# A change to a kernel

A Trainium2 kernel in Tile. Each change is traced through the code before it is run; then its result is given, and at the end why.

## The inputs

From the reference program:

~~~python
D_MODEL = 1024
BATCH = 1
SEQ = 2048
DEPTH = 1
DEC_BATCH = 8
DEC_SEQ = 4
PAST_LEN = 16384
PAGE_SIZE = 128
D_MIX = D_MODEL
D_RWKV = D_MIX // 2
D_POOL = D_MIX - D_RWKV
HEAD_SIZE = 64
N_HEADS = D_RWKV // HEAD_SIZE
D_DECAY_LORA = 64
D_AAA_LORA = 64
POOL_WINDOWS = (2, 4, 8, 16)
N_POOL_GROUPS = len(POOL_WINDOWS)
POOL_GROUP = D_POOL // N_POOL_GROUPS
POOL_BUF = max(POOL_WINDOWS) - 1
D_SHIFT = 3 * D_RWKV + D_DECAY_LORA + D_AAA_LORA
D_IN = D_SHIFT + D_RWKV + 2 * D_POOL
NORM_EPS = 1e-6
GN_EPS = 64e-5
L2_EPS = 1e-12
kernel_name = "hymba_rwkv7_pool_decode_step"
_drawn_inputs = setup_inputs
def setup_inputs(seed: int = 0) -> dict:
    key = jax.random.key(seed)
    ks = jax.random.split(key, 24)
    n = jax.random.normal
    L = DEPTH
    return {
        "x_prompt": n(ks[0], (BATCH, SEQ, D_MODEL), jnp.float32),
        "x_sample": n(ks[1], (DEC_BATCH, DEC_SEQ, D_MODEL), jnp.float32),
        "state_shift": n(ks[2], (L, DEC_BATCH, D_SHIFT), jnp.float32),
        "state_wkv": 0.3 * n(ks[3], (L, DEC_BATCH, N_HEADS, HEAD_SIZE, HEAD_SIZE), jnp.float32),
        "state_pool": n(ks[4], (L, DEC_BATCH, POOL_BUF, D_POOL), jnp.float32),
        "norm_w": 1.0 + 0.05 * n(ks[5], (L, D_MODEL), jnp.float32),
        "w_in": n(ks[6], (L, D_MODEL, D_IN), jnp.float32) * D_MODEL ** -0.5,
        "mu_shift": jax.random.uniform(ks[7], (L, D_SHIFT), jnp.float32),
        "w_decay_b": 0.1 * n(ks[8], (L, D_DECAY_LORA, D_RWKV), jnp.float32) * D_DECAY_LORA ** -0.5,
        "w0": n(ks[9], (L, D_RWKV), jnp.float32),
        "w_aaa_b": 0.5 * n(ks[10], (L, D_AAA_LORA, D_RWKV), jnp.float32) * D_AAA_LORA ** -0.5,
        "a0": 0.1 * n(ks[11], (L, D_RWKV), jnp.float32),
        "k_k": 0.85 + 0.1 * n(ks[12], (L, D_RWKV), jnp.float32),
        "k_a": 1.0 + 0.1 * n(ks[13], (L, D_RWKV), jnp.float32),
        "r_k": 0.1 * n(ks[14], (L, N_HEADS, HEAD_SIZE), jnp.float32),
        "gn_w": 1.0 + 0.05 * n(ks[15], (L, D_RWKV), jnp.float32),
        "gn_b": 0.02 * n(ks[16], (L, D_RWKV), jnp.float32),
        "pool_w": n(ks[17], (L, N_POOL_GROUPS, POOL_GROUP, POOL_GROUP), jnp.float32) * POOL_GROUP ** -0.5,
        "pool_scale": 0.5 + 0.1 * n(ks[18], (L, D_POOL), jnp.float32),
        "w_out": n(ks[19], (L, D_MIX, D_MODEL), jnp.float32) * D_MIX ** -0.5,
        "norm_f": 1.0 + 0.05 * n(ks[20], (D_MODEL,), jnp.float32),
    }
def setup_inputs(seed=0):
    import zlib
    import numpy as np
    out = dict(_drawn_inputs(seed))
    spreads = {}
    factors = {'w_decay_b': 4.87, 'gn_w': 3.021, 'gn_b': 7.329}
    for name, (base, spread) in spreads.items():
        noise = np.random.default_rng([zlib.crc32(name.encode()), seed]).standard_normal(out[name].shape)
        drawn = base * np.exp(spread * noise) if base else spread * noise
        out[name] = __import__('jax').numpy.asarray(drawn.astype(out[name].dtype))
    for name, factor in factors.items():
        out[name] = (out[name] * factor).astype(out[name].dtype)
    return out
~~~

## The kernel

This version passes the check below. Parts that the changes do not touch are left out, as marked.

~~~python
import math
from contextlib import ExitStack
import concourse.bass as bass
import concourse.tile as tile
from concourse import mybir
from concourse.masks import make_identity
from concourse._compat import with_exitstack
F32 = mybir.dt.float32
F32R = mybir.dt.float32r
I32 = mybir.dt.int32
AF = mybir.ActivationFunctionType
ALU = mybir.AluOpType
P = 128
T = 2048
D = 1024
G = 512
NG = T // G
KC = D // P
NPAIR = 4
CH = 64
NCH = G // CH
# ... lines 22 to 28 left out
NS = SB * ST
XB = 12
MU, NW, W0, A0, KK, KA, RK, GW, GB, PSC, NPAR = 0, 13, 21, 25, 29, 33, 37, 41, 45, 49, 53
def rsqrt_newton(nc, pool, out, v, shape, nm, iters=3):
# ... lines 33 to 37 left out
    for _ in range(iters):
# ... lines 39 to 42 left out
def tile_trunk(ctx, tc, xT, xtok, xsT, xstok, par, w_in, wlora, pool_w, w_out, norm_f, st_shift, st_wkv, st_pool,
               y_p, y_s, nsh_p, nwkv_p, npool_p, nsh_s, nwkv_s, npool_s):
    nc = tc.nc
    V, A, PE, GP = nc.vector, nc.scalar, nc.tensor, nc.gpsimd
    mult, add, sub = ALU.mult, ALU.add, ALU.subtract
    cp = ctx.enter_context(tc.tile_pool(name="cp", bufs=1))
    sb = ctx.enter_context(tc.tile_pool(name="sb", bufs=2))
    ps = ctx.enter_context(tc.tile_pool(name="ps", bufs=1, space=bass.MemoryType.PSUM))
    dr = ctx.enter_context(tc.tile_pool(name="dr", bufs=2, space=bass.MemoryType.DRAM))
    do = ctx.enter_context(tc.tile_pool(name="do", bufs=1, space=bass.MemoryType.DRAM))
    def bank(tag, name, bufs, shape=(P, 512)):
        return ps.tile(list(shape), F32, tag=tag, name=name, bufs=bufs)
    ident = cp.tile([P, P], F32, tag="ident", name="ident")
    make_identity(nc, ident)
    ones = cp.tile([P, P], F32, tag="ones", name="ones")
    GP.memset(ones, 1.0)
    bones = cp.tile([P, P], F32, tag="bones", name="bones")
# ... lines 60 to 65 stand in the diff
    dmask = cp.tile([P, 8, 32], F32, tag="dmask", name="dmask")
    GP.memset(dmask, 0.0)
    dm2 = dmask.rearrange("p m t -> p (m t)")
    for q in range(4):
        GP.memset(dm2[32 * q:32 * q + 32, q::36], 1.0)
    cinv = cp.tile([P, 16], F32, tag="cinv", name="cinv")
    for t in range(16):
        GP.memset(cinv[:, t:t + 1], 1.0 / (t + 1))
    pr = cp.tile([P, NPAR], F32, tag="pr", name="pr")
    nc.sync.dma_start(pr, par)
    om = cp.tile([P, 13], F32, tag="om", name="om")
    V.tensor_scalar(out=om, in0=pr[:, MU:MU + 13], scalar1=-1.0, scalar2=1.0, op0=mult, op1=add)
    h0 = cp.tile([P, 8], F32, tag="h0", name="h0")
    V.tensor_scalar(out=h0, in0=pr[:, W0:W0 + 8], scalar1=0.5, scalar2=None, op0=mult)
    nkk = cp.tile([P, 4], F32, tag="nkk", name="nkk")
    V.tensor_scalar(out=nkk, in0=pr[:, KK:KK + 4], scalar1=-0.5, scalar2=None, op0=mult)
    hka = cp.tile([P, 4], F32, tag="hka", name="hka")
    V.tensor_scalar(out=hka, in0=pr[:, KA:KA + 4], scalar1=0.5, scalar2=None, op0=mult)
    oka = cp.tile([P, 4], F32, tag="oka", name="oka")
    V.tensor_scalar(out=oka, in0=pr[:, KA:KA + 4], scalar1=-0.5, scalar2=1.0, op0=mult, op1=add)
    lw = sb.tile([P, 512], F32, tag="t1", name="lw")
    nc.sync.dma_start(lw, wlora[0])
    lwx = sb.tile([P, 512], F32, tag="t1", name="lwx")
    nc.sync.dma_start(lwx, wlora[1])
    lwh = cp.tile([P, 2, 512], F32R, tag="lwh", name="lwh")
    A.activation(lwh[0:64, 0, :], lw[0:64], AF.Copy)
    A.activation(lwh[64:128, 0, :], lwx[64:128], AF.Copy)
    A.activation(lwh[0:64, 1, :], lwx[0:64], AF.Copy)
    A.activation(lwh[64:128, 1, :], lw[64:128], AF.Copy)
    lwl = cp.tile([P, 512], F32R, tag="lwl", name="lwl")
    V.tensor_tensor(out=lwl[0:64], in0=lw[0:64], in1=lwh[0:64, 0, :].bitcast(F32), op=sub)
    V.tensor_tensor(out=lwl[64:128], in0=lw[64:128], in1=lwh[64:128, 1, :].bitcast(F32), op=sub)
    pw = cp.tile([P, 4, P], F32, tag="pw", name="pw")
    nc.sync.dma_start(pw, pool_w)
    carry = cp.tile([P, 13], F32, tag="carry", name="carry")
    V.memset(carry, 0.0)
    pcarry = cp.tile([P, 4, 15], F32, tag="pcarry", name="pcarry")
    V.memset(pcarry, 0.0)
    sst = cp.tile([P, NPAIR, 2, CH], F32, tag="sst", name="sst")
    V.memset(sst[64:128], 0.0)
    lam2 = []
    for i in range(2):
        l = cp.tile([P, NCH, CH + 1], F32, tag=f"lam{i}", name=f"lam{i}")
# ... lines 109 to 111 left out
    spr = cp.tile([P, NM, NS], F32, tag="spr", name="spr")
# ... lines 113 to 115 left out
        V.tensor_tensor(out=sm[:n, :k], in0=ss[:n, :k, 0], in1=ss[:n, :k, 1], op=add)
        V.tensor_scalar(out=sm[:n, :k], in0=sm[:n, :k], scalar1=1.0 / D, scalar2=NORM_EPS, op0=mult, op1=add)
        rsqrt_newton(nc, sb, rs[:n, :k], sm[:n, :k], [n, k], nm)
        return rs
    def sumsq(x, out, nm):
        j = sb.tile([P, 512], mybir.dt.bfloat16, tag="tmp", name=f"junk_{nm}", bufs=3)
        A.activation(j[:x.shape[0]], x, AF.Square, accum_out=out)
    def split_x(kc, x_kc, rb, hi, lo, nm):
        xn = sb.tile([P, 512], F32, tag="xn", name=f"xn_{nm}_{kc}")
        n = x_kc.shape[-1]
        V.scalar_tensor_tensor(out=xn[:, :n], in0=x_kc, scalar=pr[:, NW + kc:NW + kc + 1], in1=rb, op0=mult, op1=mult)
        xv = xn[:, :n]
        if len(hi.shape) == 3:
            xv = xv.rearrange("p (a b) -> p a b", a=2)
        A.activation(hi, xv, AF.Copy)
        V.tensor_tensor(out=lo, in0=xv, in1=hi.bitcast(F32), op=sub)
    def bcast_rows(rs, cols, n, nm):
        rb = bank("mm", f"rb_{nm}", 2)
        for i in range(cols):
            dg = sb.tile([P, P], F32, tag="sn", name=f"dg_{nm}_{i}")
            V.tensor_scalar(out=dg[:n, :n], in0=ident[:n, :n], scalar1=rs[:n, i:i + 1], scalar2=None, op0=mult)
            PE.matmul(rb[:, i * n:(i + 1) * n], ones[:n, :], dg[:n, :n], start=True, stop=True)
        rbs = sb.tile([P, cols * n], F32, tag=f"rbs{cols}", name=f"rbs_{nm}", bufs=1)
        A.activation(rbs, rb[:, :cols * n], AF.Copy)
        return rbs
    def stats(g, ret):
# ... lines 142 to 154 left out
        if g == NG - 1:
            yield
            ret["rbs"] = yield from one(xstok, NS, 1, "s")
            ret["sxr"] = sb.tile([P, KC, NS], F32, tag="sxr", name="sxr", bufs=1)
            nc.sync.dma_start(ret["sxr"], xsT)
    def prep_x(g, st, xs, kcs):
        last = g == NG - 1
        n = G + NS if last else G
        for kc in kcs:
            xr = sb.tile([P, 512], F32, tag="xr", name=f"xr_{g}_{kc}")
            nc.sync.dma_start(xr, xT[kc, :, g * G:(g + 1) * G])
            hi = sb.tile([P, n], F32R, tag="xh", name=f"xh_{g}_{kc}", bufs=XB)
            lo = sb.tile([P, n], F32R, tag="xl", name=f"xl_{g}_{kc}", bufs=XB)
            halves = lambda t: t.rearrange("p (a b) -> p a b", a=2)
            tok = (lambda t: halves(t)[:, :, 0:256]) if last else (lambda t: t)
            split_x(kc, xr, st["rb"], tok(hi), tok(lo), f"g{g}")
            if last:
                split_x(kc, st["sxr"][:, kc, :], st["rbs"], halves(hi)[:, :, 256:272], halves(lo)[:, :, 256:272], "s")
            xs.append((hi, lo))
            yield
    def proj(g, m, xs):
        raw = sb.tile([P, KC, P], F32, tag="wr", name=f"wr_{g}_{m}")
        nc.sync.dma_start(raw, w_in[m])
        hi = sb.tile([P, KC, P], F32R, tag="wh", name=f"wh_{g}_{m}")
        lo = sb.tile([P, KC, P], F32R, tag="wl", name=f"wl_{g}_{m}")
        A.activation(hi, raw, AF.Copy)
        V.tensor_tensor(out=lo, in0=raw, in1=hi.bitcast(F32), op=sub)
        last = g == NG - 1
        segs = []
        w = 272 if last else 512
        for s in range(2 if last else 1):
            pp = bank("pp", f"pp_{g}_{m}_{s}", 2)
            c = slice(s * w, (s + 1) * w)
            for kc in range(KC):
# ... lines 189 to 195 stand in the diff
                A.activation(spr[:, m, 16 * s:16 * s + 16], pp[:, 256:272], AF.Copy)
                segs.append((pp, 256 * s, 256))
            else:
                segs.append((pp, 0, G))
        return segs
    def shift(g, m, segs, tag, bufs=2):
        t1 = sb.tile([P, 512], F32, tag="t1", name=f"t1_{g}_{m}")
        o = sb.tile([P, 512], F32, tag=tag, name=f"{tag}_{g}_{m}", bufs=bufs)
        mu = pr[:, MU + m:MU + m + 1]
        for pp, a, n in segs:
            e = a + n
            A.activation(t1[:, a:e], pp[:, :n], AF.Identity, scale=om[:, m:m + 1])
            V.scalar_tensor_tensor(out=o[:, a + 1:e], in0=pp[:, 0:n - 1], scalar=mu, in1=t1[:, a + 1:e],
                                   op0=mult, op1=add)
            V.scalar_tensor_tensor(out=o[:, a:a + 1], in0=carry[:, m:m + 1], scalar=mu, in1=t1[:, a:a + 1],
                                   op0=mult, op1=add)
            V.tensor_copy(carry[:, m:m + 1], pp[:, n - 1:n])
        return o
    def lora_in(g, pp):
        xs = shift(g, 12, pp, "tmp", 3)
        sw = sb.tile([P, 512], F32R, tag="sw", name=f"sw_{g}", bufs=1)
        sa = sb.tile([P, 512], F32R, tag="sa", name=f"sa_{g}", bufs=1)
        th = sb.tile([P, 512], F32, tag="t1", name=f"lth_{g}")
        A.activation(th[0:64], xs[0:64], AF.Tanh)
        A.activation(sw[0:64], th[0:64], AF.Copy)
        V.tensor_tensor(out=sw[64:128], in0=th[0:64], in1=sw[0:64].bitcast(F32), op=sub)
        A.activation(sa[64:128], xs[64:128], AF.Copy)
        V.tensor_tensor(out=sa[0:64], in0=xs[64:128], in1=sa[64:128].bitcast(F32), op=sub)
        return sw, sa
    def lora_out(g, j, w, st):
        z = bank("mm", f"z_{g}_{j}_{w}", 2)
        c = slice(j * P, (j + 1) * P)
        PE.matmul(z, lwh[:, w, c], st, start=True, stop=False)
        r = slice(64 * w, 64 * w + 64)
        PE.matmul(z, lwl[r, c], st[r], start=False, stop=True)
        t = sb.tile([P, 512], F32, tag=f"th{w}", name=f"th{w}_{g}_{j}", bufs=1)
        A.activation(t, z, AF.Tanh, scale=0.5, bias=h0[:, 4 * w + j:4 * w + j + 1])
        return t
    def gate(g, m, segs, tag):
        t1 = sb.tile([P, 512], F32, tag="t1", name=f"gt_{g}_{m}")
        sg = sb.tile([P, 512], F32, tag=tag, name=f"{tag}_{g}_{m}", bufs=2 if tag == "sg" else 1)
        for pp, a, n in segs:
            A.activation(t1[:, a:a + n], pp[:, :n], AF.Tanh, scale=0.5)
            V.scalar_tensor_tensor(out=sg[:, a:a + n], in0=t1[:, a:a + n], scalar=1.0, in1=pp[:, :n], op0=add, op1=mult)
        return sg
# ... lines 241 to 246 stand in the diff
        for _ in range(n):
            if not q:
                return
            try:
                next(q[0])
            except StopIteration:
                q.pop(0)
    def drain(lane):
# ... lines 255 to 266 stand in the diff
        ths = lora_out(g, j, 0, sw)
        tha = lora_out(g, j, 1, sa)
        V.tensor_scalar(out=ths, in0=ths, scalar1=0.5, scalar2=0.5, op0=mult, op1=add)
        cs = sb.tile([P, 512], F32, tag="cs", name=f"cs_{nm}", bufs=1)
        V.tensor_tensor_scan(out=cs, data0=rmask.rearrange("p c t -> p (c t)"), data1=ths, initial=0.0,
                             op0=mult, op1=add)
        lam = lam2[(g * NPAIR + j) % 2]
        A.activation(lam[:, :, 1:], c3(cs), AF.Exp, scale=-DECAY_C)
        A.activation(cs, cs, AF.Exp, scale=DECAY_C)
        lc = sb.tile([P, 2, NCH], F32, tag="lc", name=f"lc_{nm}", bufs=3)
        for h in range(2):
            A.activation(lc[64:128, h, :], lam[64 * h:64 * h + 64, :, CH], AF.Copy)
        u["lc"] = lc
        k = shift(g, 4 + j, (yield from proj(g, 4 + j, xs)), "kps", 1)
        while alive[0] >= 2:
            for l in ("prod", "solve", "chain"):
# ... lines 283 to 289 stand in the diff
                               in1=lam[:, :, 0:CH], op0=mult, op1=mult)
# ... lines 291 to 302 stand in the diff
        for h in range(2):
            for b in range(2):
                nc.sync.dma_start(dS[b, h:h + 1],
                                    sqs[64 * h:64 * h + 1].rearrange("p (c b t) -> p b c t", b=2, t=32)[:, b])
        r = shift(g, j, (yield from proj(g, j, xs)), "rps", 1)
        V.tensor_tensor(out=AR[:, 1, :, 64:128], in0=c3(r), in1=lam[:, :, 1:], op=mult)
# ... lines 309 to 322 stand in the diff
        if j == NPAIR - 1 and g < NG - 1:
            drain("x")
            lanes["x"].append(prep_x(g + 1, nst, nxs, range(XB - KC, KC)))
        yield from pool_out(g, j, xs, d)
        u["sg"] = gate(g, 13 + j, (yield from proj(g, 13 + j, xs)), "sg")
    def products(g, j, u):
        nm = f"{g}_{j}"
        AR, BK = u["AR"], u["BK"]
        for _ in range(2):
            yield
        HT = sb.tile([P, 2, NCH, 64], F32, tag="HT", name=f"HT_{nm}")
        BKt = sb.tile([P, 2, NCH, 64], F32, tag="BKt", name=f"BKt_{nm}")
# ... lines 335 to 343 stand in the diff
            A.activation(AR[0:64, :, cr, :], pa[0:64], AF.Copy)
            yield
        v = AR[0:64].rearrange("p h c (s t) -> p (h c) s t", s=2)
        GP.affine_select(out=v, in_=v, pattern=[[0, 2 * NCH], [1, 2], [1, 64]], compare_op=ALU.is_ge, fill=0.0,
                         base=-1, channel_multiplier=-1)
# ... lines 349 to 359 stand in the diff
    def solve(g, j, u):
        nm = f"{g}_{j}"
        HT, dS = u["HT"], u["dS"]
        dA = dr.tile([2, 16, 32, 32], F32, tag="dA", name=f"dA_{nm}")
        TT = HT.rearrange("i h c t -> i (h c) t")
        for b in range(2):
            nc.sync.dma_start(dA[b].rearrange("p i t -> i p t"), TT[32 * b:32 * b + 32, :, 32 * b:32 * b + 32])
        L = sb.tile([P, 32, 32], F32, tag="L", name=f"L_{nm}", bufs=1)
        a2 = sb.tile([P, 32], F32, tag="a2", name=f"a2_{nm}")
        for q in range(4):
            nc.sync.dma_start(a2[32 * q:32 * q + 32], dS.rearrange("b h c t -> (b h c) t"))
            nc.sync.dma_start(L[32 * q:32 * q + 32], dA.rearrange("b p i t -> (b p) i t"))
        for _ in range(3):
            yield
        V.tensor_scalar(out=a2, in0=a2, scalar1=L2_EPS, scalar2=None, op0=add)
        V.reciprocal(a2, a2)
        GP.tensor_tensor(out=L, in0=L, in1=a2.unsqueeze(1).broadcast_to([P, 32, 32]), op=mult)
        X = sb.tile([P, 8, 32], F32, tag="X", name=f"X_{nm}", bufs=1)
        GP.tensor_tensor(out=X, in0=dmask, in1=a2.unsqueeze(1).broadcast_to([P, 8, 32]), op=mult)
        for i in range(31):
            n, w = i // 4 + 1, 31 - i
            tm = sb.tile([P, 80], F32, tag="Xt", name=f"Xt_{nm}_{i}")
            tm = tm[:, :n * w].rearrange("p (n w) -> p n w", w=w)
            GP.tensor_tensor(out=tm, in0=X[:, :n, i:i + 1].broadcast_to([P, n, w]),
                            in1=L[:, i:i + 1, i + 1:].broadcast_to([P, n, w]), op=mult)
            GP.tensor_tensor(out=X[:, :n, i + 1:], in0=X[:, :n, i + 1:], in1=tm, op=add)
            if i % 4 == 3:
                yield
        dX = dr.tile([2, 16, 8, 4, 32], F32, tag="dX", name=f"dX_{nm}")
        for q in range(4):
            nc.sync.dma_start(dX.rearrange("b p m q t -> q (b p) m t")[q], X[32 * q:32 * q + 32])
        GP.memset(TT[32:64, :, 0:32], 0.0)
# ... lines 392 to 398 stand in the diff
        yield
        q1 = bank("mm", f"q1_{nm}", 2, (P, 16, 32))
        for p in range(16):
            PE.matmul(q1[32:64, p, :], TT[0:32, p, 32:64], T11[:, p, :], start=True, stop=True)
        qs = sb.tile([64, 16, 32], F32, tag="tmp", name=f"qs_{nm}", bufs=3)
        A.activation(qs[32:64], q1[32:64], AF.Copy)
        yield
        q2 = bank("mm", f"q2_{nm}", 2, (P, 16, 32))
        for p in range(16):
            PE.matmul(q2[0:32, p, :], qs[32:64, p, :], TT[32:64, p, 32:64], start=True, stop=True)
        A.activation(TT[0:32, :, 32:64], q2[0:32], AF.Copy)
        lanes["chain"].append(pair_chain(g, j, u))
# ... lines 411 to 426 stand in the diff
        for cc in range(NCH):
            c2, c = divmod(cc, 2)
            sv = cur[:, c]
            if cc == NCH - 1:
                dst = sst[64:128, j]
            elif c == 0:
                dst = cur[64:128, 1, :, 0, :]
# ... lines 434 to 440 stand in the diff
            A.activation(pc, ch[0:64, 0], AF.Copy)
            yield
            for h in range(2):
                PE.matmul(ch[64:128, 1, h, :], HT[0:64, h, cc, :], pc[:, h, :], start=True, stop=True)
            A.activation(sv[64:128, :, 1, :], ch[64:128, 1], AF.Copy)
            yield
            for h in range(2):
                PE.matmul(ch[64:128, 2, h, :], BKt[:, h, cc, :], sv[:, h, 1, :], start=True, stop=True)
# ... lines 449 to 458 stand in the diff
        bs = sb.tile([P, 8, 6], F32, tag="bs", name=f"bs_{nm}")
        for i in range(k):
            V.bn_stats(out=bs[:n, i, :], in_=Y[:, i, :])
        st = sb.tile([P, 4, 8], F32, tag="st", name=f"st_{nm}")
        mean, dif, var, rs = (st[:n, i, :k] for i in range(4))
        b = bs[:n, :k]
        V.tensor_tensor(out=mean, in0=b[:, :, 1], in1=b[:, :, 4], op=add)
        V.tensor_tensor(out=dif, in0=b[:, :, 1], in1=b[:, :, 4], op=sub)
        V.tensor_tensor(out=var, in0=b[:, :, 2], in1=b[:, :, 5], op=add)
        V.tensor_tensor(out=dif, in0=dif, in1=dif, op=mult)
        V.scalar_tensor_tensor(out=var, in0=dif, scalar=16.0, in1=var, op0=mult, op1=add)
        V.tensor_scalar(out=var, in0=var, scalar1=1.0 / 64, scalar2=GN_EPS, op0=mult, op1=add)
        V.tensor_scalar(out=mean, in0=mean, scalar1=0.5, scalar2=None, op0=mult)
        rsqrt_newton(nc, sb, rs, var, [n, k], nm)
        V.tensor_tensor(out=yn, in0=Y, in1=mean.unsqueeze(2).broadcast_to([n, k, 64]), op=sub)
        V.tensor_tensor(out=yn, in0=yn, in1=rs.unsqueeze(2).broadcast_to([n, k, 64]), op=mult)
    def pair_back(g, j, u, Y):
        nm = f"{g}_{j}"
        yn = sb.tile([P, 8, 64], F32, tag="tmp", name=f"yn_{nm}", bufs=3)
        group_norm(Y.rearrange("p a h v -> p (a h) v"), yn, P, 8, nm)
        for _ in range(3):
            yield
        tr = bank("tr", f"try_{nm}", 1)
        for i in range(4):
            PE.transpose(tr[:, i * P:(i + 1) * P], yn[:, 2 * i:2 * i + 2, :].rearrange("p h v -> p (h v)"), ident)
        o1 = sb.tile([P, 512], F32, tag="o1", name=f"o1_{nm}", bufs=1)
        V.scalar_tensor_tensor(out=o1, in0=tr, scalar=pr[:, GW + j:GW + j + 1], in1=u["bv"], op0=mult, op1=add)
        og = sb.tile([P, 512], F32, tag="og", name=f"og_{nm}", bufs=1)
        V.scalar_tensor_tensor(out=og, in0=o1, scalar=pr[:, GB + j:GB + j + 1], in1=u["sg"], op0=add, op1=mult)
        nc.sync.dma_start(o_d[j, :, g * G:(g + 1) * G], og)
        alive[0] -= 1
    def pool_sums(gi, ext, n, mk):
        w = WINS[gi]
        src, lo, width = ext, 0, 1
        while width < w:
            need = 15 - (w - 2 * width)
            m = 15 + n - need
            dst = mk(m)
            a = need - lo
            V.tensor_tensor(out=dst, in0=src[..., a:a + m], in1=src[..., a - width:a - width + m], op=add)
            src, lo, width = dst, need, 2 * width
        return src
    def pool_in(g, i, xs):
        nm = f"{g}_{i}"
        w = WINS[i]
        pp = yield from proj(g, 17 + i, xs)
        ue = sb.tile([P, 15 + G], F32, tag="ue", name=f"ue_{nm}", bufs=1)
        V.tensor_copy(ue[:, 0:15], pcarry[:, i, :])
        for q, a, n in pp:
            A.activation(ue[:, 15 + a:15 + a + n], q[:, :n], AF.Copy)
        V.tensor_copy(pcarry[:, i, :], ue[:, G:])
        cnt = [0]
        def mk(m):
            cnt[0] += 1
            t = sb.tile([P, 15 + G], F32, tag="tmp", name=f"us_{nm}_{cnt[0]}", bufs=3)
# ... lines 514 to 516 left out
        if g == 0:
            V.tensor_scalar(out=tot[:, w - 1:], in0=tot[:, w - 1:], scalar1=1.0 / w, scalar2=None, op0=mult)
            V.tensor_tensor(out=tot[:, :w - 1], in0=tot[:, :w - 1], in1=cinv[:, :w - 1], op=mult)
            V.tensor_tensor(out=d, in0=tot, in1=ue[:, 15:], op=sub)
        else:
            V.scalar_tensor_tensor(out=d, in0=tot, scalar=1.0 / w, in1=ue[:, 15:], op0=mult, op1=sub)
        return d
    def pool_out(g, i, xs, d):
        nm = f"{g}_{i}"
        sg = gate(g, 21 + i, (yield from proj(g, 21 + i, xs)), "th0")
        po = bank("mm", f"po_{nm}", 2)
        PE.matmul(po, pw[:, i, :], d, start=True, stop=True)
        og = sb.tile([P, 512], F32, tag="og", name=f"ogp_{nm}", bufs=1)
        V.scalar_tensor_tensor(out=og, in0=po, scalar=pr[:, PSC + i:PSC + i + 1], in1=sg, op0=mult, op1=mult)
# ... lines 531 to 537 stand in the diff
    slab = {"at": 0, "n": 0}
    def F(shape, nm):
        n = math.prod(shape[1:])
        if slab["at"] + n > slab["n"]:
            t, slab["n"], k = slabs.pop(0)
            slab["t"] = sb.tile([P, slab["n"]], F32, tag=t, name="slab_" + nm, bufs=k)
            slab["at"] = 0
        v = slab["t"][:shape[0], slab["at"]:slab["at"] + n]
        slab["at"] += n
        d = "abcd"[:len(shape) - 1]
        if len(shape) == 2:
            return v
        return v.rearrange(f"p ({' '.join(d)}) -> p {' '.join(d)}", **{x: y for x, y in zip(d, shape[1:])})
    def sample(ret):
# ... lines 552 to 574 left out
        V.tensor_tensor(out=pv, in0=pv, in1=p13, op=sub)
        V.tensor_tensor(out=pv, in0=pv, in1=b32(pr[:, MU:MU + 13], 13), op=mult)
        V.tensor_tensor(out=pv, in0=pv, in1=p13, op=add)
# ... lines 578 to 582 left out
        for w in range(2):
            z = bank("mm", f"s_z{w}", 2)
            rr = slice(64 * w, 64 * w + 64)
            for j in range(4):
                PE.matmul(z[:, j * NS:(j + 1) * NS], lw[rr, j * P:(j + 1) * P], lx[rr], start=True, stop=True)
# ... lines 588 to 594 left out
        ths, tha = th
        V.tensor_scalar(out=ths, in0=ths, scalar1=0.5, scalar2=0.5, op0=mult, op1=add)
# ... lines 597 to 600 left out
        cs = F([P, 4, NS], "s_cs")
        fl = lambda ap: ap.rearrange("p a b -> p (a b)")
        V.tensor_tensor_scan(out=fl(cs), data0=fl(rm), data1=fl(ths), initial=0.0, op0=mult, op1=add)
        lam = F([P, 4, SB, ST + 1], "s_lam")
        V.memset(lam, 1.0)
        A.activation(lam[:, :, :, 1:], seq(cs), AF.Exp, scale=-DECAY_C)
        A.activation(cs, cs, AF.Exp, scale=DECAY_C)
        yield
        lc = F([64, 4, 2, SB], "s_lc")
        for h in range(2):
            A.activation(lc[:, :, h, :], lam[64 * h:64 * h + 64, :, :, ST], AF.Copy)
        yield
        AR = F([P, 4, 2, NS], "s_AR")
        BK = F([P, 4, 2, NS], "s_BK")
        t = F([P, 4, NS], "s_t")
        kk = F([P, 4, NS], "s_kk")
        V.tensor_tensor(out=kk, in0=k, in1=b32(pr[:, KK:KK + 4], 4), op=mult)
        V.tensor_tensor(out=seq(AR[:, :, 0, :]), in0=seq(kk), in1=lam[:, :, :, 0:ST], op=mult)
        V.tensor_tensor(out=seq(AR[:, :, 1, :]), in0=seq(r), in1=lam[:, :, :, 1:], op=mult)
        V.tensor_tensor(out=kk, in0=kk, in1=kk, op=mult)
        V.tensor_tensor(out=cs, in0=k, in1=cs, op=mult)
        V.tensor_tensor(out=t, in0=tha, in1=b32(nkk, 4), op=mult)
        V.tensor_tensor(out=t, in0=t, in1=b32(nkk, 4), op=add)
        V.tensor_tensor(out=BK[:, :, 0, :], in0=cs, in1=t, op=mult)
        V.tensor_tensor(out=t, in0=tha, in1=b32(hka, 4), op=mult)
        V.tensor_tensor(out=t, in0=t, in1=b32(oka, 4), op=add)
        V.tensor_tensor(out=BK[:, :, 1, :], in0=cs, in1=t, op=mult)
        yield
        pd = F([P, 4, NS], "s_pd")
        V.tensor_tensor(out=pd, in0=AR[:, :, 1, :], in1=BK[:, :, 1, :], op=mult)
        V.tensor_tensor(out=pd, in0=pd, in1=b32(pr[:, RK:RK + 4], 4), op=mult)
        bo = bank("mm", "s_bo", 2)
        PE.matmul(bo[:, :4 * NS], bones, fl(pd), start=True, stop=True)
        bv = F([P, 4, NS], "s_bv")
        V.tensor_tensor(out=bv, in0=bo[:, :4 * NS].rearrange("p (j n) -> p j n", n=NS), in1=v, op=mult)
# ... lines 636 to 638 left out
        for h in range(2):
            A.activation(A2[:, :, h], AR[64 * h:64 * h + 64], AF.Copy)
            A.activation(B2[:, :, h], BK[64 * h:64 * h + 64], AF.Copy)
        yield
        dn = bank("mm", "s_dn", 2)
        for j in range(4):
            PE.matmul(dn[0:NS, 2 * j:2 * j + 2], kk[:, j, :], bones[:, 0:128:64], start=True, stop=True)
        dd = F([32, 8], "s_dd")
        V.tensor_scalar(out=dd, in0=dn[0:NS, 0:8], scalar1=L2_EPS, scalar2=None, op0=add)
# ... lines 648 to 650 left out
        for s, nm in ((0, "s_Ab"), (1, "s_Ak")):
            pa = bank("mm", nm + "p", 2, (P, 8, 2, NS))
            for j in range(4):
                for h in range(2):
                    PE.matmul(pa[0:NS, 2 * j + h], B2[:, j, h, s, :], A2[:, j, h].rearrange("p a n -> p (a n)"),
                              start=True, stop=True)
            a = F([32, 8, 2, NS], nm)
            V.tensor_tensor(out=a, in0=pa[0:NS],
                            in1=bm.rearrange("p s b t -> p s (b t)").unsqueeze(1).broadcast_to([32, 8, 2, NS]),
                            op=mult)
            am.append(a)
        Ab, Ak = am
        yield
        vt = F([32, 8, 64], "s_vt")
        tr = bank("tr", "s_trv", 1)
        for j in range(4):
            PE.transpose(tr[0:NS, j * P:(j + 1) * P], v[:, j, :], ident)
        A.activation(vt.rearrange("p h v -> p (h v)"), tr[0:NS], AF.Copy)
        bt = F([64, 8, 64], "s_bt")
        tr = bank("tr", "s_trb", 1, (P, 8, 64))
        for j in range(4):
            for h in range(2):
                PE.transpose(tr[0:64, 2 * j + h, :], B2[:, j, h].rearrange("p a n -> p (a n)"), ident[0:64, 0:64])
        A.activation(bt, tr[0:64], AF.Copy)
        yield
        p1 = bank("mm", "s_p1", 2, (P, 8, SB, 2, ST))
        for hd in range(8):
            s0 = sb.tile([64, SB, 64], F32, tag="SV", name=f"s_s0_{hd}")
            nc.sync.dma_start(s0, st_wkv[:, hd])
            for b in range(SB):
                PE.matmul(p1[0:64, hd, b], s0[:, b, :], A2[:, hd // 2, hd % 2, :, b * ST:(b + 1) * ST],
                          start=True, stop=True)
        yield
        p1s = F([64, 8, 2, SB, ST], "s_p1s")
        for i in range(2):
            A.activation(p1s[:, :, i], p1[0:64, :, :, i, :], AF.Copy)
        p1m = p1s.rearrange("p h a b t -> p h a (b t)")
        yield
        pp = bank("pa", "s_pp", 1, (P, 8, 64))
        for hd in range(8):
            PE.matmul(pp[0:NS, hd, :], p1m[:, hd, 0, :], ident[0:64, 0:64], start=True, stop=False)
            PE.matmul(pp[0:NS, hd, :], Ak[:, hd, 0, :], vt[:, hd, :], start=False, stop=True)
        d64 = dd.unsqueeze(2).broadcast_to([32, 8, 64])
        P0 = F([32, 8, 64], "s_P0")
        A.activation(P0, pp[0:NS], AF.Copy)
        sa = F([32, 8, 64], "s_sa")
# ... lines 697 to 709 stand in the diff
            PE.matmul(Y[0:NS, hd, :], Ab[:, hd, 1, :], sa[:, hd, :], start=False, stop=True)
        yield
        bq3 = bq.unsqueeze(2).broadcast_to([32, SB, 64])
        for hd in range(8):
            rh = sb.tile([64, SB, 64], F32, tag="vps", name=f"s_rh_{hd}")
            V.tensor_tensor(out=rh[0:32], in0=sa[:, hd:hd + 1, :].broadcast_to([32, SB, 64]), in1=bq3, op=mult)
            V.tensor_tensor(out=rh[32:64], in0=vt[:, hd:hd + 1, :].broadcast_to([32, SB, 64]), in1=bq3, op=mult)
            un = bank("mm", f"s_un{hd}", 2, (P, SB, 64))
            PE.matmul(un[0:64], bt[:, hd, :], rh, start=True, stop=True)
            s0 = sb.tile([64, SB, 64], F32, tag="SV", name=f"s_s1_{hd}")
            nc.sync.dma_start(s0, st_wkv[:, hd])
            V.tensor_tensor(out=s0, in0=un[0:64], in1=s0, op=add)
            V.tensor_tensor(out=s0, in0=s0, in1=lc[:, hd // 2, hd % 2, :].unsqueeze(2).broadcast_to([64, SB, 64]),
                            op=mult)
            nc.sync.dma_start(nwkv_s[:, hd], s0)
            yield
        yield
        og = F([P, 8, NS], "s_og")
        yn = F([32, 8, 64], "s_yn")
        group_norm(Y[0:NS], yn, NS, 8, "s")
        tr = bank("tr", "s_try", 1)
        for j in range(4):
            PE.transpose(tr[:, j * NS:(j + 1) * NS], yn[:, 2 * j:2 * j + 2, :].rearrange("p h v -> p (h v)"),
                         ident[0:NS, 0:NS])
        o4 = og[:, 0:4, :]
        V.tensor_tensor(out=o4, in0=tr[:, :4 * NS].rearrange("p (j n) -> p j n", n=NS), in1=b32(pr[:, GW:GW + 4], 4),
                        op=mult)
        V.tensor_tensor(out=o4, in0=o4, in1=b32(pr[:, GB:GB + 4], 4), op=add)
        V.tensor_tensor(out=o4, in0=o4, in1=bv, op=add)
        yield
        ues = [F([P, 2, SB, 15 + ST], f"s_ue{i}") for i in range(2)]
        pst = F([P, 4, SB, 15], "s_ps")
        nc.sync.dma_start(pst, st_pool)
        for i, ue in enumerate(ues):
            V.tensor_copy(ue[:, :, :, 0:15], pst[:, 2 * i:2 * i + 2])
# ... lines 745 to 747 left out
        po = bank("mm", "s_po", 2)
        for i in range(4):
# ... lines 750 to 756 left out
            V.scalar_tensor_tensor(out=d, in0=tot, scalar=1.0 / WINS[i], in1=ue[:, :, 15:], op0=mult, op1=sub)
            yield
            PE.matmul(po[:, i * NS:(i + 1) * NS], pw[:, i, :], d.rearrange("p b t -> p (b t)"), start=True, stop=True)
        V.tensor_tensor(out=og[:, 4:8, :], in0=po[:, :4 * NS].rearrange("p (j n) -> p j n", n=NS),
                        in1=b32(pr[:, PSC:PSC + 4], 4), op=mult)
        yield
        sg = F([P, 8, NS], "s_sg")
        for o, m in ((0, 13), (4, 21)):
            A.activation(sg[:, o:o + 4, :], spr[:, m:m + 4, :], AF.Tanh, scale=0.5)
            V.scalar_tensor_tensor(out=sg[:, o:o + 4, :], in0=sg[:, o:o + 4, :], scalar=1.0, in1=spr[:, m:m + 4, :],
                                   op0=add, op1=mult)
        V.tensor_tensor(out=og, in0=og, in1=sg, op=mult)
        ret["s"] = og
        yield
# ... lines 771 to 777 stand in the diff
                raw = sb.tile([P, 512], F32, tag="xr", name=f"wo_{c}_{n}")
                nc.sync.dma_start(raw, w_out[c, :, n * 512:(n + 1) * 512])
                if n == 0 or c < XB - 8:
                    hi = sb.tile([P, 512], F32R, tag="xh", name=f"woh_{c}_{n}", bufs=XB)
                    lo = sb.tile([P, 512], F32R, tag="xl", name=f"wol_{c}_{n}", bufs=XB)
                else:
                    hi, lo = spots[2 * (c - XB + 8):2 * (c - XB + 8) + 2]
                A.activation(hi, raw, AF.Copy)
                V.tensor_tensor(out=lo, in0=raw, in1=hi.bitcast(F32), op=sub)
                out[c, n] = (hi, lo)
        return out
    def out_tile(o, res, dst, n, wo, nm):
        hi = sb.tile([P, KC, P], F32R, tag="wh", name=f"oh_{nm}")
        lo = sb.tile([P, KC, P], F32R, tag="wl", name=f"ol_{nm}")
        A.activation(hi[:, :, :n], o, AF.Copy, scale=0.5)
        V.scalar_tensor_tensor(out=lo[:, :, :n], in0=o, scalar=0.5, in1=hi[:, :, :n].bitcast(F32), op0=mult, op1=sub)
        x = sb.tile([P, D], F32, tag="AR", name=f"xo_{nm}")
        nc.sync.dma_start(x[:n], res)
        ss = sb.tile([P, 4, 2], F32, tag="ss", name=f"ss_{nm}")
        for f in range(2):
            pp = bank("pp", f"po_{nm}_{f}", 2)
            for c in range(8):
# ... lines 800 to 806 stand in the diff
            sumsq(x[:n, f * 512:(f + 1) * 512], ss[:n, 0, f:f + 1], f"{nm}_{f}")
        rs = rstd_of(ss, n, 1, nm)
        for f in range(2):
            c = slice(f * 512, (f + 1) * 512)
            V.scalar_tensor_tensor(out=x[:n, c], in0=x[:n, c], scalar=rs[:n, 0:1], in1=nf[f][:n], op0=mult, op1=mult)
        nc.sync.dma_start(dst, x[:n])
    def main():
        st, xs = {}, []
        for _ in stats(0, st):
            pass
        for _ in prep_x(0, st, xs, range(KC)):
            pass
        for g in range(NG):
            nst, nxs = {}, []
            lst = lora_in(g, (yield from proj(g, 12, xs)))
            for j in range(NPAIR):
                if g < NG - 1:
                    if j == 1:
                        lanes["x"].append(stats(g + 1, nst))
                    if j == 3:
                        lanes["x"].append(prep_x(g + 1, nst, nxs, range(XB - KC)))
# ... lines 828 to 830 left out
        drain("prod")
# ... lines 832 to 835 left out
    for f, t in enumerate(("kps", "rps")):
        nf.append(sb.tile([P, 512], F32, tag=t, name=f"nf{f}", bufs=1))
# ... lines 838 to 840 left out
    def outs():
        for i in range(T // P):
            o = sb.tile([P, KC, P], F32, tag="wr", name=f"oi_{i}")
            if i >= T // P - 4:
                drain("solve")
                while alive[0]:
                    step("chain")
# ... lines 848 to 855 left out
    def tail():
        drain("solve")
# ... lines 858 to 864 left out
def kernel(x_prompt, x_sample, state_shift, state_wkv, state_pool, norm_w, w_in, mu_shift, w_decay_b, w0, w_aaa_b, a0,
# ... lines 866 to 876 left out
    ins = {
        "xT": c(xp.T).reshape(KC, P, T),
        "xtok": c(xp),
        "xsT": c(xs.reshape(NS, KC, P).transpose(2, 1, 0)),
        "xstok": c(xs),
        "par": par,
        "w_in": c(a(w_in)[0].reshape(KC, P, NM, P).transpose(2, 1, 0, 3)),
# ... lines 884 to 896 left out
    args = [nc.dram_tensor("in_" + n, v.shape, mybir.dt.from_np(v.dtype), kind="ExternalInput").ap()
            for n, v in ins.items()]
# ... lines 899 to 901 left out
    r = run_bass_kernel_spmd(nc, [{"in_" + n: v for n, v in ins.items()}], core_ids=[0]).results[0]
# ... lines 903 to 913 left out
~~~

## The check

Each version is built for the chip and then run in the instruction-level simulator with its race detector on. The run must end, and the outputs must be finite and agree with the reference within bounds. A version can fail by a data race, a semaphore race, a deadlock, NaN or inf, wrong values, a read of memory that it has not written, or a refusal by the build. The simulator fills memory that was never written with NaN and refuses most reads of bytes that still belong to an earlier tile. Tile gives a tile its slot at its first write; tiles of one tag take their slots in the order in which the code first writes them, while other ready work may be reordered; a deadlock over slots is found when the kernel is built.

## Change 1, to the kernel above

~~~diff
--- before.py
+++ after.py
@@ -60,6 +60,8 @@
     GP.memset(bones, 0.0)
     for h in range(2):
         GP.memset(bones[64 * h:64 * h + 64, 64 * h:64 * h + 64], 1.0)
+    bonr = cp.tile([P, P], F32R, tag="bonr", name="bonr")
+    A.activation(bonr, bones, AF.Copy)
     rmask = cp.tile([P, NCH, CH], F32, tag="rmask", name="rmask")
     GP.memset(rmask, 1.0)
     GP.memset(rmask[:, :, 0:1], 0.0)
@@ -189,7 +191,7 @@
                 xh, xl = xs[kc]
                 PE.matmul(pp[:, :w], hi[:, kc, :], xh[:, c], start=(kc == 0), stop=False)
                 PE.matmul(pp[:, :w], hi[:, kc, :], xl[:, c], start=False, stop=False)
-                PE.matmul(pp[:, :w], lo[:, kc, :], xh[:, c], start=False, stop=(kc == KC - 1))
+                mark[0] = PE.matmul(pp[:, :w], lo[:, kc, :], xh[:, c], start=False, stop=(kc == KC - 1))
                 if kc % (4 if last else 2) == (3 if last else 1):
                     yield
             if last:
@@ -241,6 +243,7 @@
     def c3(ap):
         return ap.rearrange("p (c t) -> p c t", t=CH)
     alive = [0]
+    mark = [None]
     lanes = {"prod": [], "solve": [], "chain": [], "x": [], "tail": []}
     def step(lane, n=1):
         q = lanes[lane]
@@ -255,12 +258,22 @@
         while lanes[lane]:
             step(lane)
     def run(gen):
-        for i, _ in enumerate(gen):
-            step("prod")
-            step("solve")
-            step("chain", 2)
+        for _ in gen:
+            with tc.issue_after(mark[0].ins):
+                step("prod")
+                step("solve")
+                step("chain", 2)
             step("x")
             step("tail")
+    def head_sums(x, nm):
+        hi = sb.tile([P, 512], F32R, tag="tmp", name=f"h_{nm}", bufs=3)
+        A.activation(hi, x, AF.Copy)
+        lo = sb.tile([P, 512], F32R, tag="t1", name=f"l_{nm}")
+        V.tensor_tensor(out=lo, in0=x, in1=hi.bitcast(F32), op=sub)
+        s = bank("mm", nm, 2)
+        PE.matmul(s, bonr, hi, start=True, stop=False)
+        PE.matmul(s, bonr, lo, start=False, stop=True)
+        return s
     def pair_front(g, j, xs, nxs, lst, nst, u):
         nm = f"{g}_{j}"
         sw, sa = lst
@@ -283,7 +296,7 @@
                 step(l)
         alive[0] += 1
         AR = sb.tile([P, 2, NCH, P], F32, tag="AR", name=f"AR_{nm}")
-        BK = sb.tile([P, 2, NCH, P], F32, tag="BK", name=f"BK_{nm}", bufs=1)
+        BK = sb.tile([P, NCH, P], F32, tag="BK", name=f"BK_{nm}", bufs=1)
         kk2 = sb.tile([P, 512], F32, tag="tmp", name=f"kk2_{nm}", bufs=3)
         A.activation(kk2, k, AF.Square, scale=pr[:, KK + j:KK + j + 1])
         V.scalar_tensor_tensor(out=AR[:, 1, :, 0:64], in0=c3(k), scalar=pr[:, KK + j:KK + j + 1],
@@ -291,12 +304,10 @@
         V.tensor_tensor(out=cs, in0=k, in1=cs, op=mult)
         ab = sb.tile([P, 512], F32, tag="tmp", name=f"ab_{nm}", bufs=3)
         A.activation(ab, tha, AF.Identity, scale=nkk[:, j:j + 1], bias=nkk[:, j:j + 1])
-        V.tensor_tensor(out=BK[:, 1, :, 64:128], in0=c3(cs), in1=c3(ab), op=mult)
+        V.tensor_tensor(out=BK[:, :, 64:128], in0=c3(cs), in1=c3(ab), op=mult)
         A.activation(tha, tha, AF.Identity, scale=hka[:, j:j + 1], bias=oka[:, j:j + 1])
-        V.tensor_tensor(out=BK[:, 1, :, 0:64], in0=c3(cs), in1=c3(tha), op=mult)
-        nc.sync.dma_start(BK[64:128, 0], BK[0:64, 1])
-        sq = bank("mm", f"sq_{nm}", 2)
-        PE.matmul(sq, bones, kk2, start=True, stop=True)
+        V.tensor_tensor(out=BK[:, :, 0:64], in0=c3(cs), in1=c3(tha), op=mult)
+        sq = head_sums(kk2, f"sq_{nm}")
         sqs = sb.tile([P, 512], F32, tag="tmp", name=f"sqs_{nm}", bufs=3)
         A.activation(sqs, sq, AF.Copy)
         dS = dr.tile([2, 2, NCH, 32], F32, tag="dS", name=f"dS_{nm}")
@@ -309,14 +320,13 @@
         nc.sync.dma_start(AR[64:128, 0], AR[0:64, 1])
         prod = sb.tile([P, 512], F32, tag="tmp", name=f"prod_{nm}", bufs=3)
         V.scalar_tensor_tensor(out=c3(prod), in0=AR[:, 1, :, 64:128], scalar=pr[:, RK + j:RK + j + 1],
-                               in1=BK[:, 1, :, 0:64], op0=mult, op1=mult)
+                               in1=BK[:, :, 0:64], op0=mult, op1=mult)
         u.update(AR=AR, BK=BK, dS=dS)
         lanes["prod"].append(products(g, j, u))
         d = yield from pool_in(g, j, xs)
         v = shift(g, 8 + j, (yield from proj(g, 8 + j, xs)), "vps", 2)
         u["v"] = v
-        bo = bank("mm", f"bo_{nm}", 2)
-        PE.matmul(bo, bones, prod, start=True, stop=True)
+        bo = head_sums(prod, f"bo_{nm}")
         bv = sb.tile([P, 512], F32, tag="bv", name=f"bv_{nm}")
         V.tensor_tensor(out=bv, in0=bo, in1=v, op=mult)
         u["bv"] = bv
@@ -335,9 +345,10 @@
         for c2 in range(NCH // 2):
             pa = bank("pa", f"pa_{nm}_{c2}", 1, (P, 2, 2, P))
             for h in range(2):
+                hr = slice(64 * h, 64 * h + 64)
                 for c in range(2):
                     cc = 2 * c2 + c
-                    PE.matmul(pa[:, h, c, :], BK[64:128, h, cc, :], AR[64:128, h, cc, :], start=True, stop=True)
+                    PE.matmul(pa[:, h, c, :], BK[hr, cc, :], AR[hr, 1, cc, :], start=True, stop=True)
             cr = slice(2 * c2, 2 * c2 + 2)
             A.activation(HT[0:64, :, cr, :], pa[64:128, :, :, 0:64], AF.Copy)
             A.activation(HT[64:128, :, cr, :], pa[64:128, :, :, 64:128], AF.Copy)
@@ -349,11 +360,11 @@
         v = HT[64:128].rearrange("p h c t -> p (h c) t")
         GP.affine_select(out=v, in_=v, pattern=[[0, 2 * NCH], [1, 64]], compare_op=ALU.is_ge, fill=0.0,
                          base=0, channel_multiplier=-1)
-        for h in range(2):
-            tr = bank("tr", f"trb_{nm}_{h}", 1, (P, NCH, 64))
-            for c in range(NCH):
-                PE.transpose(tr[:, c, :], BK[64:128, h, c, :], ident[64:128, 64:128])
-            A.activation(BKt[:, h], tr, AF.Copy)
+        for b in range(2):
+            tr = bank("tr", f"trb_{nm}_{b}", 1, (P, 4, 2, 64))
+            for c in range(4):
+                PE.transpose(tr[:, c].rearrange("p h k -> p (h k)"), BK[:, 4 * b + c, :], ident)
+            A.activation(BKt[:, :, 4 * b:4 * b + 4, :].rearrange("p h c k -> p c h k"), tr, AF.Copy)
             yield
         u.update(HT=HT, BKt=BKt)
         lanes["solve"].append(solve(g, j, u))
@@ -392,7 +403,7 @@
         for b in range(2):
             nc.sync.dma_start(TT[32 * b:32 * b + 32, :, 32 * b:32 * b + 32],
                                 dX[b].rearrange("p m q t -> (m q) p t"))
-        for _ in range(3):
+        for _ in range(20):
             yield
         T11 = sb.tile([32, 16, 32], F32, tag="tmp", name=f"T11_{nm}", bufs=3)
         V.transpose(T11, TT[0:32, :, 0:32])
@@ -411,16 +422,13 @@
     def pair_chain(g, j, u):
         nm = f"{g}_{j}"
         AR, HT, BKt, lc, v = u["AR"], u["HT"], u["BKt"], u["lc"], u["v"]
-        Y = bank("py", f"Y_{nm}", 1, (P, NCH // 2, 2, 64))
+        Y = sb.tile([P, NCH // 2, 2, 64], F32, tag="yt", name=f"Y_{nm}", bufs=1)
         def stacks(c2):
             s = sb.tile([P, 2, 2, 2, 64], F32, tag="SV", name=f"SV_{nm}_{c2}")
-            tr = bank("tr", f"trv_{nm}_{c2}", 1, (P, 4, 64))
+            tr = bank("tr", f"trv_{nm}_{c2}", 1, (P, 2, 64))
+            PE.transpose(tr.rearrange("p h v -> p (h v)"), v[:, c2 * P:(c2 + 1) * P], ident)
             for c in range(2):
-                cc = 2 * c2 + c
-                PE.transpose(tr[0:64, 2 * c:2 * c + 2].rearrange("p h v -> p (h v)"),
-                             v[:, cc * CH:(cc + 1) * CH], ident)
-            A.activation(s[0:64].rearrange("p c h s v -> p (c h) s v"),
-                         tr[0:64].unsqueeze(2).broadcast_to([64, 4, 2, 64]), AF.Copy)
+                A.activation(s[0:64, c], tr[64 * c:64 * c + 64].unsqueeze(2).broadcast_to([64, 2, 2, 64]), AF.Copy)
             return s
         cur = stacks(0)
         A.activation(cur[64:128, 0, :, 0, :], sst[64:128, j], AF.Copy)
@@ -434,7 +442,7 @@
             else:
                 cur = stacks(c2 + 1)
                 dst = cur[64:128, 0, :, 0, :]
-            ch = bank("ch", f"ch_{nm}_{cc}", 1, (P, 4, 2, 64))
+            ch = bank("ch", f"ch_{nm}_{cc}", 2, (P, 4, 2, 64))
             for h in range(2):
                 PE.matmul(ch[0:64, 0, h, :], AR[:, h, cc, 0:64], sv[:, h, 0, :], start=True, stop=True)
             pc = sb.tile([64, 2, 64], F32, tag="pc", name=f"pc_{nm}_{cc}")
@@ -449,10 +457,10 @@
             sn = sb.tile([P, 2, 64], F32, tag="sn", name=f"sn_{nm}_{cc}")[64:128]
             V.tensor_tensor(out=sn, in0=ch[64:128, 2], in1=sv[64:128, :, 0, :], op=add)
             V.tensor_tensor(out=dst, in0=sn, in1=lc[64:128, :, cc:cc + 1].broadcast_to([64, 2, 64]), op=mult)
-            yo = slice(64 * c, 64 * c + 64)
             for h in range(2):
-                PE.matmul(Y[yo, c2, h, :], AR[:, h, cc, 64:128], sv[:, h, 0, :], start=True, stop=False)
-                PE.matmul(Y[yo, c2, h, :], HT[64:128, h, cc, :], sv[64:128, h, 1, :], start=False, stop=True)
+                PE.matmul(ch[64:128, 0, h, :], AR[:, h, cc, 64:128], sv[:, h, 0, :], start=True, stop=False)
+                PE.matmul(ch[64:128, 0, h, :], HT[64:128, h, cc, :], sv[64:128, h, 1, :], start=False, stop=True)
+            A.activation(Y[64 * c:64 * c + 64, c2], ch[64:128, 0], AF.Copy)
             yield
         yield from pair_back(g, j, u, Y)
     def group_norm(Y, yn, n, k, nm):
@@ -531,7 +539,7 @@
         nc.sync.dma_start(o_d[4 + i, :, g * G:(g + 1) * G], og)
     def b32(ap, k):
         return ap.unsqueeze(2).broadcast_to([P, k, NS])
-    slabs = [("BKt", 1024, 2), ("BKt", 1024, 2), ("HT", 1024, 2)]
+    slabs = [("BKt", 1024, 2), ("HT", 1024, 2), ("yt", 512, 1)]
     slabs += [(t, 512, b) for t, b in (("xn", 2), ("xn", 2), ("t1", 2), ("t1", 2), ("sw", 1), ("sa", 1), ("th0", 1),
                                        ("th1", 1), ("cs", 1), ("rbs4", 1), ("bv", 2), ("bv", 2), ("sg", 2), ("sg", 2),
                                        ("o1", 1), ("og", 1))]
@@ -697,13 +705,13 @@
         V.tensor_tensor(out=sa, in0=P0, in1=d64, op=mult)
         for it in range(ST - 1):
             yield
-            x = bank("ch", f"s_it{it}", 1, (P, 8, 64))
+            x = bank("ch", f"s_it{it}", 2, (P, 8, 64))
             for hd in range(8):
                 PE.matmul(x[0:NS, hd, :], Ab[:, hd, 0, :], sa[:, hd, :], start=True, stop=True)
             V.tensor_tensor(out=sa, in0=x[0:NS], in1=P0, op=add)
             V.tensor_tensor(out=sa, in0=sa, in1=d64, op=mult)
         yield
-        Y = bank("py", "s_Y", 1, (P, 8, 64))
+        Y = bank("ch", "s_Y", 2, (P, 8, 64))
         for hd in range(8):
             PE.matmul(Y[0:NS, hd, :], p1m[:, hd, 1, :], ident[0:64, 0:64], start=True, stop=False)
             PE.matmul(Y[0:NS, hd, :], Ak[:, hd, 1, :], vt[:, hd, :], start=False, stop=False)
@@ -771,7 +779,7 @@
     def load_wout():
         out = {}
         spare = [sb.tile([P, n, 512], F32R, tag=t, name="wo1_" + t, bufs=b)
-                 for t, n, b in (("BK", 4, 1), ("L", 2, 1), ("HT", 2, 2))]
+                 for t, n, b in (("BK", 2, 1), ("L", 2, 1), ("HT", 2, 2), ("BKt", 2, 2))]
         spots = [t[:, i, :] for t in spare for i in range(t.shape[1])]
         for n in range(2):
             for c in range(8):
@@ -800,7 +808,7 @@
                 wh, wl = wo[c, f]
                 PE.matmul(pp[:n], hi[:, c, :n], wh, start=(c == 0), stop=False)
                 PE.matmul(pp[:n], hi[:, c, :n], wl, start=False, stop=False)
-                PE.matmul(pp[:n], lo[:, c, :n], wh, start=False, stop=(c == 7))
+                mark[0] = PE.matmul(pp[:n], lo[:, c, :n], wh, start=False, stop=(c == 7))
                 if c % 2:
                     yield
             V.tensor_tensor(out=x[:n, f * 512:(f + 1) * 512], in0=pp[:n], in1=x[:n, f * 512:(f + 1) * 512], op=add)
~~~

### Trace

1. The hunks in order.
- `bonr`: F32R copy of `bones`, pool `cp`.
- `proj`: `mark[0]` keeps the last matmul of each `kc`.
- `mark = [None]`.
- `run`: lanes prod, solve and chain step under `tc.issue_after(mark[0].ins)`. New `head_sums` uses tags "tmp" (3), "t1" (2) and bank "mm".
- `BK` shrinks to [P, NCH, P], and its SBUF-to-SBUF DMA goes. `sq` and `bo` come from `head_sums`.
- `products`: the `pa` matmuls read partitions `hr`, 0:64 or 64:128. The `BK` transposes become full 128×128 into "tr".
- `solve`: 20 yields in place of 3.
- `pair_chain`: `Y` moves to SBUF tag "yt" (1). `stacks` does one transpose. "ch" gets 2 banks. The Y matmuls go to `ch[64:128, 0]`, followed by a ScalarE copy.
- `slabs`: one "BKt" entry goes and "yt" comes in.
- `sample`: `x` and `Y` use "ch"; tag "py" disappears.
- `load_wout`: spare spots come from BK, L, HT and BKt.
- `out_tile`: sets `mark[0]`.

2. Is `mark[0]` None at the first use? `main` exhausts `stats` and `prep_x` itself. Its first yield is in `proj(0, 12, xs)` at kc=1, after `mark[0] = PE.matmul(...)`. So it is set.

3. PSUM count: mm 2, pp 2, tr 1, pa 1, ch 2 = 8 banks. `ch` is 4·2·64·4 = 2048 B, `trb` is 4·2·64·4 = 2048 B and `trv` is 512 B. Each fits one bank.

4. The `pa` matmuls. `pa = bank("pa", ..., 1, (P, 2, 2, P))` holds 512 fp32 columns, one bank. Before the change all four matmuls read partitions 64:128. Now, for c2=0:
- h=0, c=0: `BK[0:64, 0, :]`, `AR[0:64, 1, 0, :]`, columns 0:128, partitions 0..127.
- h=0, c=1: rows 0:64, columns 128:256.
- h=1, c=0: `BK[64:128, 0, :]`, `AR[64:128, 1, 0, :]`, columns 256:384, partitions 0..127.
- h=1, c=1: rows 64:128, columns 384:512.
The Trainium skill, "TensorE: Matmul & The Clock Gate", says the row tile follows the operands' start partition, and that small-K matmuls in distinct row groups run concurrently. With K=64, h=0 is row tile 0 and h=1 is row tile 64. M=128, so both write all four quadrants of the same bank.

5. Does anything separate the second matmul from the third? No yield and no other engine's instruction lies between them. Their columns are disjoint, so there is no data dependency. Between two TensorE instructions on one bank Tile gives queue order only, which does not suffice across row tiles. The Trainium skill, "PSUM — Partial Sum Buffer", states that different row tiles may not access one bank at the same time, that software must synchronise them, and that two such writes raise the collision error. c2=1, 2, 3 repeat the pattern. This is a bank conflict, first in `products(0, 0)`.

6. Are the values of that hunk right? The old `BK[64:128, 0]` and `AR[64:128, 0]` were DMA copies of `[0:64, 1]`, so the new reads take the same data at its source. `AR[:, 1, :, 0:64]`, `AR[:, 1, :, 64:128]` and both halves of `BK` are written before `products` is appended.
`A.activation(AR[0:64, :, cr, :], pa[0:64])` overwrites `AR[0:64, 1]` for chunks `cr` only. That comes after those chunks' matmuls, since it reads their output; c2+1 reads other chunks. The DMA into `AR[64:128, 0]` is traced earlier, so Tile orders the overwrite after it.

7. The chain's Y group. `AR[:, h, cc, 64:128]` has K=128 with start=True, then `HT[64:128, ...]` has K=64 from partition 64, on the same output bytes. They share array rows 64:128 and run in program order, so this is not the disjoint pair of step 5.
start=True clears the written-bits of quadrants 2 and 3. Slots 1 and 2 there are closed groups. h=0 closes before h=1 starts. `ch[0:64, 0]` lies in other quadrants. The copy to `Y[64c:64c+64, c2]` runs for cc=0..7 and fills both halves of c2=0..3 before `group_norm` reads `Y`.

8. Transposes. `BK[:, 4b+c, :]` is [128 (h k), 128], so `tr[:, c]` is [128, (h k)]. The copy into `BKt` viewed "p c h k" matches, and b=0, 1 cover chunks 0..7.
In `stacks`, `v[:, c2*128:(c2+1)*128]` gives tokens on partitions. `tr[64c:64c+64]` is chunk 2·c2+c, broadcast over s into `s[0:64, c]` of shape [64, 2, 2, 64]. Layouts agree.

9. "tmp" slots, 3 in all. First call: `kk2` and `ab` are written; the readers of `ab` are traced; `hi` takes the third slot; `sqs` takes whichever frees. Lane tiles `T11` and `qs` may hold slots: `T11` is read by `q1` one step later.
Second call: `prod` now as before stays live across `pool_in` and `shift`, and `hi` needs one more slot. If `d` is also "tmp", that makes three; its allocation is in lines left out. `d` is read only in the later `pool_out`. A `T11` written in the last step before `head_sums` would then leave no slot for `hi` until `q1` runs, and `q1` is traced later. Whether that alignment arises under 20 yields cannot be counted from the printed lines. A slot deadlock stays possible but unproven.

10. Slabs. The total falls from 3·1024 + 16·512 = 11264 to 2·1024 + 17·512 = 10752 elements. The list of `F` calls is partly left out, so the fit cannot be summed. The "yt" slab waits for the last chain's `Y`, released in `pair_back`. In `sample`, `x` (three trips) and `Y` share two "ch" slots; each `x` is released after its add, and only `Y` stays long.

11. `load_wout`: spots 2+2+2+2 = 8. For n=1, c=4..7 takes `spots[0:2]` up to `spots[6:8]`. The "BK" spare is 2·512·4 = 4096 B, equal to the new `BK` (8·128·4). "BKt" now has one slab and one spare on 2 slots. SBUF changes by −4096 B (BK), +2048 B (yt) and +512 B (`bonr`), a net fall.

12. `head_sums` operands: `bonr`, `hi` and `lo` are all F32R and each is written before its matmul; `bonr` holds exact 0 and 1. The `issue_after` edges point to an instruction traced earlier on the same engine and add ordering only.

13. Weighing. The slot deadlock of step 9 and the slab overflow of step 10 would appear at build, but both rest on unseen lines. The conflict of steps 4 and 5 follows from the printed lines and stands on every schedule: row tiles 0 and 64 write the single "pa" bank back to back with only queue order between them. A build check could refuse it outright. The forecast is that the race detector reports a PSUM bank conflict in the first `products`.

Verdict before the run: it fails with a data race (chance of passing: 14 in 100).

### Result

The version failed with a data race.

~~~text
PsumBankConflict: PSUM bank conflict (core 0): PE WRITE(pa_0_0_0_466) and the earlier PE WRITE(pa_0_0_0_466) both use PSUM bank 4, partitions 0-31, and nothing orders them: the earlier instruction is PE instruction #106 and engine PE is only synchronized with PE instructions through #80. PSUM collision: two Tensor Engine matmuls from different row tiles (stationary operands at SBUF partitions 0 and 64, tiling mode 64x128) write the same PSUM bank quadrant (partitions 0-127 and 0-127) without ordering. The PE array runs different row tiles of one tiling mode concurrently; on trn2 this is NRT error 1004 (PSUM_COLLISION) at 4 or more fp32 columns per matmul and silently wrong sums at 1-2 columns.
Prior Instruction I-468 :  PE Matmult out=[dt.float32@pa_0_0_0_466_set+128:[[512, 128], [1, 128]]] in=[dt.float32@AR_0_0_373_set+1152:[[2048, 64], [1, 128]], dt.float32@BK_0_0_374_set+128:[[1024, 64], [1, 128]]] start_tensor_calc=True stop_tensor_calc=True tile_size=(64, 128) tile_position=(0, 0) 
Current Instruction I-469 :  PE Matmult out=[dt.float32@pa_0_0_0_466_set+256:[[512, 128], [1, 128]]] in=[dt.float32@AR_0_0_373_set+132096:[[2048, 64], [1, 128]], dt.float32@BK_0_0_374_set+65536:[[1024, 64], [1, 128]]] start_tensor_calc=True stop_tensor_calc=True tile_size=(64, 128) tile_position=(64, 0) 
~~~

## Trying a fix

Steps 4 and 5 found it: I-468 (h=0, c=1, `BK` partition 0) and I-469 (h=1, c=0, partition 64) write `pa_0_0_0_466`, bank 4, on queue order alone. Each `pa` tile needs one row tile; all eight banks are taken, so regroup chunks by head.

~~~diff
--- before.py
+++ after.py
@@ -343,15 +343,15 @@
         HT = sb.tile([P, 2, NCH, 64], F32, tag="HT", name=f"HT_{nm}")
         BKt = sb.tile([P, 2, NCH, 64], F32, tag="BKt", name=f"BKt_{nm}")
-        for c2 in range(NCH // 2):
-            pa = bank("pa", f"pa_{nm}_{c2}", 1, (P, 2, 2, P))
-            for h in range(2):
-                hr = slice(64 * h, 64 * h + 64)
-                for c in range(2):
-                    cc = 2 * c2 + c
-                    PE.matmul(pa[:, h, c, :], BK[hr, cc, :], AR[hr, 1, cc, :], start=True, stop=True)
-            cr = slice(2 * c2, 2 * c2 + 2)
-            A.activation(HT[0:64, :, cr, :], pa[64:128, :, :, 0:64], AF.Copy)
-            A.activation(HT[64:128, :, cr, :], pa[64:128, :, :, 64:128], AF.Copy)
-            A.activation(AR[0:64, :, cr, :], pa[0:64], AF.Copy)
+        for hb in range(4):
+            h, b = divmod(hb, 2)
+            pa = bank("pa", f"pa_{nm}_{hb}", 1, (P, 4, P))
+            hr = slice(64 * h, 64 * h + 64)
+            for c in range(4):
+                cc = 4 * b + c
+                PE.matmul(pa[:, c, :], BK[hr, cc, :], AR[hr, 1, cc, :], start=True, stop=True)
+            cr = slice(4 * b, 4 * b + 4)
+            A.activation(HT[0:64, h, cr, :], pa[64:128, :, 0:64], AF.Copy)
+            A.activation(HT[64:128, h, cr, :], pa[64:128, :, 64:128], AF.Copy)
+            A.activation(AR[0:64, h, cr, :], pa[0:64], AF.Copy)
             yield
         v = AR[0:64].rearrange("p h c (s t) -> p (h c) s t", s=2)
~~~

Each `pa` tile now takes four matmuls of one row tile, and the next tile waits for the ScalarE copies, which waited for those matmuls. The bank and yield counts stay. Head 0's copies write `AR[0:64, 0]`, so `AR[0:64, 1]` is overwritten only after head 0's last matmul. The conflict itself should be gone. Chance of passing: 77 in 100.

The patched version passed the check.

The run confirms that the reported conflict is gone and that the outputs pass; the patched version was not run on a chip. The patch cures the fault without an added wait: one row tile writes each `pa` tile, and the single bank already made each tile wait for the last one's copies. It gives up a possible overlap of the two heads' matmuls, which needs two banks. One row tile to each `pa` tile is not the only safe form: a synchronisation between the two heads' matmuls would also meet the rule.

## Why change 1 failed

The rule comes from the Trainium skill, "PSUM — Partial Sum Buffer": different row tiles may not access one bank at the same time, and software must synchronise them. In the kernel before the change all four matmuls read `BK[64:128, ...]` and `AR[64:128, ...]`, a single row tile, which protected the shared bank.

A chip would be harmed: at 128 columns per matmul that page reports error 1004 (not run on a chip).

The trace in hindsight. The forecast was right. Steps 4 and 5 decided it and named the very pair reported, in `products(0, 0)`.

Steps 9 and 10 rested on left-out lines (the allocation of `d`, the `F` calls). The failing version was built and reached the simulator, and the patched version, which touches neither "tmp" nor the slabs, passed. That settles both doubts: no slot deadlock over "tmp", and the 10752 slab elements sufficed. Step 13's doubt about a refusal at build is settled too. Step 7's K=128 then K=64 group was already in the kernel before the change, with `Y` in PSUM as its output, and that kernel passed the simulator; on a chip it is not run.

To carry over. When a change moves the start partition of a K<128 matmul's operands, list the row tile of every matmul that writes the same PSUM tile. If two different row tiles of one tiling mode write one bank and quadrant with only TensorE queue order between them, disjoint columns do not make it safe.
